# A change to a kernel

A Trainium2 kernel in Tile. Each change is traced through the code before it is run; then its result is given, and at the end why.

## The inputs

From the reference program:

~~~python
D_MODEL = 2048
BATCH = 1
SEQ = 512
DEPTH = 1
DEC_BATCH = 1
DEC_SEQ = 256
PAST_LEN = 128
SSM_WIDTH = 1024
SSM_GROUP = 16
SSM_GROUPS = SSM_WIDTH // SSM_GROUP
SSM_STATE = 64
ATT_HEADS = 4
ATT_HEAD_DIM = 128
ATT_V_DIM = 2 * ATT_HEAD_DIM
ATT_QK_WIDTH = ATT_HEADS * 2 * ATT_HEAD_DIM
ATT_WIDTH = ATT_HEADS * ATT_V_DIM
Q_BLOCK = 128
NUM_BUCKETS = 32
MAX_DISTANCE = 128
PLE_DIM = 256
IN_WIDTH = 2 * SSM_WIDTH + 2 * ATT_QK_WIDTH + 2 * ATT_WIDTH + 2 * D_MODEL
EPS = 1e-6
kernel_name = "hybrid_s5_diffattn_encoder"
_first_inputs = setup_inputs
_narrow_inputs = setup_inputs
~~~

The reference program's inputs, by name, type and shape:

~~~text
x_prompt: float32 [1, 512, 2048]
x_sample: float32 [1, 256, 2048]
p_prompt: float32 [1, 1, 512, 256]
p_sample: float32 [1, 1, 256, 256]
rel_bias: float32 [32, 4]
norm_g: float32 [1, 2048]
w_in: float32 [1, 2048, 10240]
ssm_lambda_re: float32 [1, 2, 64, 64]
ssm_lambda_im: float32 [1, 2, 64, 64]
ssm_log_dt: float32 [1, 2, 64]
ssm_b_re: float32 [1, 2, 64, 64, 16]
ssm_b_im: float32 [1, 2, 64, 64, 16]
ssm_c_re: float32 [1, 2, 64, 16, 64]
ssm_c_im: float32 [1, 2, 64, 16, 64]
ssm_d: float32 [1, 1024]
glu_w: float32 [1, 1024, 1024]
glu_b: float32 [1, 1024]
lam_q1: float32 [1, 128]
lam_k1: float32 [1, 128]
lam_q2: float32 [1, 128]
lam_k2: float32 [1, 128]
subln_g: float32 [1, 256]
w_branch_s: float32 [1, 1024, 2048]
w_branch_a: float32 [1, 1024, 2048]
w_out: float32 [1, 2048, 2048]
ple_norm_g: float32 [1, 2048]
ple_gate_w: float32 [1, 2048, 2048]
ple_proj_w: float32 [1, 256, 2048]
final_g: float32 [2048]
~~~

## The kernel

This version passes the check below. Parts that the changes do not touch are left out, as marked.

~~~python
from collections import deque
from contextlib import ExitStack
import numpy as np
import concourse.bass as bass
from concourse import mybir
F32 = mybir.dt.float32
F32R = mybir.dt.float32r
I32 = mybir.dt.int32
AF = mybir.ActivationFunctionType
ALU = mybir.AluOpType
T = 768
NT = 6
HT = 384
D = 2048
EPS = 1e-6
G = 64
FB = 11
S5_PACE = 0.75
IDLE, MPS, ID2 = 5, 2, 2
CONSTS = (("ident", 128), ("norm_g", 16), ("mask16", 16), ("ssm_d", 8), ("final_g", 16), ("glu_b", 8), ("subg", 2),
          ("ple_g", 16), ("lamv", 4))
SEQS = ((0, 64), (64, 32))
class Lane:
    def __init__(self):
        self.q = deque()
    def add(self, gen):
        self.q.append(gen)
    def adv(self, part):
        while self.q:
            try:
                next(self.q[0])
                return
            except StopIteration:
                self.q.popleft()
                if part == "P":
                    return
def build(tc, d, dbg=None):
    nc = tc.nc
    es = ExitStack()
    with es:
        es.enter_context(tc.manual_schedule())
        _build(tc, nc, d, es, dbg)
def _build(tc, nc, d, es, dbg):
    SB = dict(reuse_waits="tile")
    cp = es.enter_context(tc.tile_pool(name="const", bufs=1, side="right"))
    wp = es.enter_context(tc.tile_pool(name="wst", bufs=3, side="right"))
    rawp = es.enter_context(tc.tile_pool(name="raw", bufs=4, side="right"))
    ar = es.enter_context(tc.tile_pool(name="arena", bufs=1, side="right"))
    sm = es.enter_context(tc.tile_pool(name="small", bufs=4, side="right"))
    st_es = ExitStack()
    spool = {}
    def open_stage(n):
        st_es.close()
        spool["p"] = st_es.enter_context(tc.tile_pool(name="stage", bufs=n, side="right"))
    open_stage(4)
    qp_es = ExitStack()
    qpool = {}
    ps = es.enter_context(tc.tile_pool(name="ps", bufs=1, space=bass.MemoryType.PSUM))
    dr = es.enter_context(tc.tile_pool(name="dr", bufs=1, space=bass.MemoryType.DRAM))
    def act(out, in_, func=AF.Copy, **kw):
        return nc.scalar.activation(out=out, in_=in_, func=func, **kw)
    def tt(out, a, b, op):
        return nc.vector.tensor_tensor(out=out, in0=a, in1=b, op=op)
    def ts(out, a, s1, s2=None, op0=ALU.mult, op1=None):
        if op1 is None:
            return nc.vector.tensor_scalar(out=out, in0=a, scalar1=s1, scalar2=None, op0=op0)
        return nc.vector.tensor_scalar(out=out, in0=a, scalar1=s1, scalar2=s2, op0=op0, op1=op1)
    def stt(out, a, s, b, op0, op1):
        return nc.vector.scalar_tensor_tensor(out=out, in0=a, scalar=s, in1=b, op0=op0, op1=op1)
    def mm(out, lhsT, rhs, start, stop, **kw):
        return nc.tensor.matmul(out, lhsT, rhs, start=start, stop=stop, **kw)
    def bank(i, name):
        return ps.tile([128, 512], F32, tag=f"b{i}", name=name)
    def dma(out, in_):
        return nc.sync.dma_start(out=out, in_=in_)
    M, A_, S_ = ALU.mult, ALU.add, ALU.subtract
    def split(h, l, x):
        act(h, x)
        tt(l, x, h.bitcast(F32), S_)
    lanes = []
    slot = [0]
    pend = []
    def later(fn, n=1):
        pend.append((slot[0] + n, fn))
    pace = [0.5]
    open_ = [False, 0.0]
    def slot_e():
        if open_[0]:
            return
        open_[0] = True
        slot[0] += 1
        due = [f for s, f in pend if s <= slot[0]]
        pend[:] = [(s, f) for s, f in pend if s > slot[0]]
        for f in due:
            f()
        for ln in lanes:
            ln.adv("E")
    def slot_p():
        open_[1] += pace[0]
        if open_[1] >= 1:
            open_[0] = False
            open_[1] -= 1
            for ln in lanes:
                ln.adv("P")
    def flush():
        for _, f in pend:
            f()
        pend.clear()
    consts = cp.tile([128, sum(n for _, n in CONSTS)], F32, name="consts")
    def cload(name):
        lo = 0
        for k, n in CONSTS:
            if k == name:
                return consts[:, lo:lo + n]
            lo += n
# ... lines 116 to 123 left out
    mhalf = cp.tile([128, NT], F32, name="mhalf")
    nc.vector.memset(mhalf, -0.5)
    def rsqrt_mean(out, ss, n):
        m = sm.tile(list(ss.shape), F32, tag="rsm", name="rsm")
        ts(m, ss, 1.0 / n, EPS, M, A_)
        nc.gpsimd.tensor_tensor(out=out, in0=m, in1=mhalf[:, :ss.shape[1]], op=ALU.pow)
    def dram(name, shape):
        return dr.tile(list(shape), F32, name="d_" + name)
# ... lines 132 to 140 left out
    dk = dram("k", (1024, T))
    dqq = dram("qq", (1024, T))
    dv = dram("v", (4, 128, NT * 256))
    dz = dram("z", (1024, 240))
    dbias = dram("bias", (4, 128, 1024))
# ... lines 146 to 148 left out
    def next_banks(n):
        r = [(rot[0] + i) % rot[1] for i in range(n)]
        rot[0] = (rot[0] + n) % rot[1]
        return r
# ... lines 153 to 155 left out
    def wload(j, parts=1):
        if j < len(pieces):
            blk, pi = pieces[j]
            r = rawp.tile([128, 1024], F32, tag="raw", name=f"raw{j}")
            blk.load(r, pi) if isinstance(blk, Quad) else None
            for i in range(0 if isinstance(blk, Quad) else parts):
                c = slice(i * 1024 // parts, (i + 1) * 1024 // parts)
                dma(r[:, c], blk.pieces[pi][:, c])
            raws[j] = r
            nloaded[0] = j + 1
    def more():
        wload(nloaded[0])
    def wsplit(j, parts=1, also=()):
        if j < len(pieces):
            r = raws.pop(j)
            h = wp.tile([128, 1024], F32R, tag="wh", name=f"wh{j}")
            l = wp.tile([128, 1024], F32R, tag="wl", name=f"wl{j}")
            for i in range(parts):
                c = slice(i * 1024 // parts, (i + 1) * 1024 // parts)
                split(h[:, c], l[:, c], r[:, c])
                if also:
                    split(*also[i])
            halves[j] = (h, l)
    HALVES = ((0, HT), (HT, T))
    def diag(items, *stages):
        for i in range(len(items) + len(stages) - 1):
            for k, f in enumerate(stages):
                if 0 <= i - k < len(items):
                    f(*items[i - k])
    class Feat:
        def __init__(self, wname, blk, K, xs, evac, rngs=HALVES, pre=None, post=None):
            n = K // 8
            self.pieces = [d[wname][blk * n + i] for i in range(n)]
            self.K, self.xs, self.evac, self.rngs = K, xs, evac, rngs
            self.pre, self.post, self.wait = pre, post, 0
        def begin(self):
            self.acc = [bank(b, "acc")[:, :r[1] - r[0]] for b, r in zip(next_banks(len(self.rngs)), self.rngs)]
        def mms(self, pi, sub, wh, wl):
            xh, xl = self.xs
            for kk in range(2 * sub, 2 * sub + 2):
                k = pi * 8 + kk
                w = slice(kk * 128, kk * 128 + 128)
                for i, (ww, xx) in enumerate(((wl, xh), (wh, xl), (wh, xh))):
                    for acc, (lo, hi) in zip(self.acc, self.rngs):
                        mm(acc, ww[:, w], xx[k][:, lo:hi], start=(k == 0 and i == 0),
                           stop=(k == self.K - 1 and i == 2))
        def end(self):
            self.evac([(slice(*r), a) for a, r in zip(self.acc, self.rngs)])
    class Proj:
        def __init__(self, wname, i, xs, evac):
            self.pieces = [d[wname][i]]
            self.i, self.xs, self.evac = i, xs, evac
            self.pre = self.post = None
            self.wait = 0
        def begin(self):
            pass
        def mms(self, pi, sub, wh, wl):
            xh, xl = self.xs
            for b in (sub,):
                acc = [bank(i, "acc") for i in next_banks(2)]
                for k in range(2):
                    w = slice((2 * b + k) * 128, (2 * b + k + 1) * 128)
                    for i, (ww, xx) in enumerate(((wh, xh), (wl, xh), (wh, xl))):
                        for a, (lo, hi) in zip(acc, HALVES):
                            mm(a[:, :HT], ww[:, w], xx[k][:, lo:hi], start=(k == 0 and i == 0),
                               stop=(k == 1 and i == 2))
                self.evac(4 * self.i + b, acc)
        def end(self):
            pass
    class Tok:
        def __init__(self, wname, first, xs, evac, order=(0, 1, 2, 3)):
            self.pieces = [d[wname][first + i] for i in order]
            self.xs, self.evac, self.order = xs, evac, order
            self.pre = self.post = None
            self.wait = 0
        def begin(self):
            bks = [bank(b, "acc") for b in next_banks(3)]
            self.acc = [bks[i // 2][:, i % 2 * 256:i % 2 * 256 + 256] for i in range(NT)]
        def mms(self, pi, sub, wh, wl):
            xh, xl = self.xs
            for kk in (sub,):
                k = self.order[pi] * 4 + kk
                n = pi * 4 + kk
                w = slice(kk * 256, kk * 256 + 256)
                for t in range(NT):
                    tk = slice(t * 128, (t + 1) * 128)
                    for i, (xx, ww) in enumerate(((xh, wl), (xl, wh), (xh, wh))):
                        mm(self.acc[t], xx[k][:, tk], ww[:, w], start=(n == 0 and i == 0 and t % 2 == 0),
                           stop=(n == 15 and i == 2), skip_group_check=True)
        def end(self):
            self.evac(list(enumerate(self.acc)))
    def store(dst, st, add):
        if add:
            nc.gpsimd.dma_start(out=dst, in_=st, accum_op=A_)
        else:
            dma(dst, st)
    class Part:
        def __init__(self, wname, blk, half, xs, dst, add):
            self.pieces = [d[wname][blk * 2 + half]]
            self.half, self.xs, self.dst, self.add = half, xs, dst, add
            self.pre = self.post = None
            self.wait = 0
        def begin(self):
            self.acc = [bank(b, "acc")[:, :HT] for b in next_banks(2)]
        def mms(self, pi, sub, wh, wl):
            xh, xl = self.xs
            for kk in range(2 * sub, 2 * sub + 2):
                k = 8 * self.half + kk
                w = slice(kk * 128, kk * 128 + 128)
                for i, (ww, xx) in enumerate(((wl, xh), (wh, xl), (wh, xh))):
                    for acc, (lo, hi) in zip(self.acc, HALVES):
                        mm(acc, ww[:, w], xx[k][:, lo:hi], start=(kk == 0 and i == 0), stop=(kk == 7 and i == 2))
        def end(self):
            st = stg()
            for i in range(2):
                act(st[:, i * HT:(i + 1) * HT], self.acc[i])
            later(lambda: store(self.dst, st, self.add))
    qbanks = [0, 1, 2, 3]
    events = []
    prod = [0]
    def run_events(every=False):
        due = [f for n, f in events if every or n <= prod[0]]
        events[:] = [(n, f) for n, f in events if not (every or n <= prod[0])]
        for f in due:
            f()
    class Quad:
        def __init__(self, wname, blks, half, xs, ts_, dsts):
            self.pieces = [d[wname][b * 2 + half] for b in blks]
            self.half, self.xs, self.t, self.dsts = half, xs, ts_, dsts
            self.pre = self.post = None
            self.w = {}
        def load(self, r, pi):
            n1, n2 = self.pieces
            if pi == 0:
                dma(r, n1)
            else:
                dma(r[:, 0:512], n2[:, 512:1024])
                dma(r[:, 512:1024], n1[:, 0:512])
        def step(self, n, j):
# ... lines 295 to 297 left out
            def wtile(tag, pool=wp, dt=F32R):
                return pool.tile([128, 1024], dt, tag=tag, name=tag)
# ... lines 300 to 326 left out
        def begin(self):
            a, b, c, f = qbanks
            self.A, self.B, self.C = (bank(i, "acc")[:, :HT] for i in (a, b, c))
            qbanks[:] = [f, b, a, c]
        def product(self, n):
# ... lines 332 to 338 left out
            wh, wl = self.w[wn]
            for kk in range(4):
                h, l = self.t[mov, kk] if mov else (xh[o + k0 + kk], xl[o + k0 + kk])
                h, l = h[:, cols], l[:, cols]
                c = slice(kk * 128, kk * 128 + 128)
                for i, (ww, xx) in enumerate(((wl, h), (wh, l), (wh, h))):
                    mm(acc, ww[:, c], xx, start=bool(first and kk == 0 and i == 0), stop=(kk == 3 and i == 2),
                       skip_group_check=True)
            e = lambda k, f: events.append((prod[0] + k, f))
            lo, hi = slice(0, HT), slice(HT, T)
            if n == 0:
                def f():
                    self.o1 = stg()
                    act(self.o1[:, lo], self.A)
# ... lines 353 to 356 left out
                def f():
                    self.o2 = stg()
                    act(self.o2[:, lo], self.A, AF.Copy, scale=-1.0)
                e(1, f)
            elif n == 3:
                def f():
                    self.o3 = stg()
                    act(self.o3[:, hi], self.C)
# ... lines 365 to 367 left out
            elif n == 5:
                e(1, lambda: act(self.o3[:, lo], self.C))
                def f():
                    store(self.dsts[1], self.o3, self.half)
                    store(self.dsts[1], self.o2, True)
                e(2, f)
            else:
                e(1, lambda: act(self.o1[:, hi], self.A))
                e(2, lambda: store(self.dsts[0], self.o1, self.half))
    def slot_tile(tag, dt=F32R):
        return ar.tile([128, T], dt, tag=tag, name=tag)
    blocks = []
    stage = {}
    def stg():
        return spool["p"].tile([128, T], F32, tag="s", name="stg")
    R = cp.tile([128, T], F32, name="R")
    ones = cp.tile([128, 128], F32, name="ones")
    nc.vector.memset(ones, 1.0)
    def token_scale(acc, rs, pes_tag):
        yield
        sp = bank(6, "ssps")
        for t in range(NT):
            mm(sp[:, 2 * t:2 * t + 2], acc[:, t * 128:(t + 1) * 128], ones[:, 0:2], True, True)
        yield
# ... lines 392 to 406 left out
    rs_x = cp.tile([128, NT], F32, name="rs_x")
    ax_es = ExitStack()
    ax = ax_es.enter_context(tc.tile_pool(name="ax", bufs=1, side="left", **SB))
    praw = ax.tile([128, 2, T], F32, tag="xr", name="praw", bufs=4)
    ph = [ax.tile([128, T], F32R, name=f"ph{k}") for k in range(2)]
    pl = [ax.tile([128, T], F32R, name=f"pl{k}") for k in range(2)]
    xraw = {}
    def x_load(i):
        if i < 8:
            xraw[i] = ax.tile([128, 2, T], F32, tag="xr", name="xr", bufs=4)
            dma(xraw[i], d["xT"][:, 2 * i:2 * i + 2])
    def x_gen():
        sqs = []
        accs = [ax.tile([128, T], F32, name=f"sqa{i}") for i in range(2)]
        def add(k, sq):
            e = nc.vector if k % 2 else nc.gpsimd
            a = accs[k % 2]
            if k < 2:
                e.tensor_copy(out=a, in_=sq)
            else:
                e.tensor_tensor(out=a, in0=a, in1=sq, op=A_)
        for s in range(10):
# ... lines 429 to 438 left out
            if 0 < s < 9:
                for i in range(2):
                    k = 2 * s - 2 + i
                    sq = ax.tile([128, T], F32, tag="sq", name="sq", bufs=3)
# ... lines 443 to 454 left out
    def ev_pp(b, acc):
        s = ax.tile([128, T], F32, tag="pps", name="pps", bufs=6)
        act(s[:, :HT], acc[0][:, :HT])
        nc.vector.tensor_copy(out=s[:, HT:], in_=acc[1][:, :HT])
        later(lambda: dma(dpp[b * 128:(b + 1) * 128, :], s))
# ... lines 460 to 462 left out
    def ev_sx(b):
        def f(it):
            st = stg()
            o = st.rearrange("p (s k) -> p k s", s=8)
            v = lambda a: a.rearrange("p (k s) -> p k s", s=8)
            diag(it, lambda r, acc: tt(o[:, r.start // 8:r.stop // 8], v(acc), v(R[:, r]), M))
            def put():
                for g in range(8):
                    dma(dsx.rearrange("(s c) (g k) -> c s g k", c=16, k=96)[:, :, 8 * b + g, :],
                        st[16 * g:16 * g + 16].rearrange("p (s k) -> p s k", s=8))
            later(put)
        return f
    SX, SZ, Q_, K_, AZ, GS, GA = 0, 8, 16, 24, 32, 40, 56
    hx = (hh, hl)
    heads = set()
    PLAIN = (GA + 12, GA + 13, GA + 14, GA + 15)
    tx = {}
    def t_prep(p):
        raw = {}
# ... lines 482 to 490 left out
        def out(m, k, x):
            h, l = slot_tile(free.pop(0)), slot_tile(free.pop(0))
            act(h, x)
            tt(l, x, h.bitcast(F32), S_)
            tx[m, k] = h, l
# ... lines 496 to 514 left out
    def x_load2(ks):
        for k in ks:
            xraw2[k] = stg()
            dma(xraw2[k], d["xT"][:, 8 + k])
    def x_split2(ks):
        for k in ks:
            x, g = xraw2.pop(k), norm_g[:, 8 + k:9 + k]
            hh[8 + k], hl[8 + k] = slot_tile(f"a{k}"), slot_tile(f"a{16 + k}")
            act(hh[8 + k], x, AF.Copy, scale=g)
            stt(hl[8 + k], x, g, hh[8 + k].bitcast(F32), M, S_)
# ... lines 525 to 539 left out
            def put():
                for i in range(2):
                    dma(dv[h][:, i * T:(i + 1) * T], st[i])
# ... lines 543 to 546 left out
    def rows(blk):
        for dst, first, n in ((dsz, SZ, 8), (dqq, Q_, 8), (dk, K_, 8), (daz, AZ, 8), (dgs, GS, 16), (dga, GA, 16)):
            if first <= blk < first + n:
                return dst[(blk - first) * 128:(blk - first + 1) * 128, :]
    def ev_raw(dst):
        def f(it):
            st = stg()
            for r, acc in it:
                act(st[:, r], acc)
            later(lambda: dma(dst, st))
        return f
# ... lines 558 to 585 left out
    end_b2 = len(blocks)
    s5c = {}
    def s5_params(sp):
        pes = ExitStack()
        pp = pes.enter_context(tc.tile_pool(name="prep", bufs=1, side="left", **SB))
        F = [128, G]
        def t_(name, shape=F, dt=F32):
            return pp.tile(list(shape), dt, name="p_" + name)
# ... lines 594 to 648 left out
        PI = 3.1415925
# ... lines 650 to 664 left out
        den, d2, nr, kr, ki = t_("den"), t_("d2"), t_("nr"), sp.tile(F, F32, name="kr"), sp.tile(F, F32, name="ki")
# ... lines 666 to 692 left out
        a8r = sp.tile([128, 2, G], F32, name="a8r")
        a8i = sp.tile([128, 2, G], F32, name="a8i")
# ... lines 695 to 698 left out
        tw = sp.tile([128, 2, G, 8], F32, name="tw")
        tq = sp.tile([128, 2, G, 8], F32, name="tq")
# ... lines 701 to 710 left out
        for h in range(4):
            bb = [bank(4, "bb"), bank(5, "bb")] if h % 2 == 0 else [bank(6, "bb"), bank(7, "bb")]
            yield
            for i in range(2):
                mm(bb[i], rb[:, h], oh[:, i * 512:(i + 1) * 512], True, True)
            yield
            o = pp.tile([128, 1024], F32, tag="bo", name="bo", bufs=2)
# ... lines 718 to 723 left out
        yield
        pes.close()
    def s5_half(hf, sp):
        tw, tq, kr, ki = (s5c[k] for k in ("tw", "tq", "kr", "ki"))
        GB = 32 * hf
        St = sp.tile([128, 96, 2, 32], F32, tag="st", name="st")
        us = {}
        def load_u(b):
            if b < 8:
                us[b] = sp.tile([128, 4, 96], F32, tag="u", name="u", bufs=3)
                g = (GB + 4 * b) * 96
                dma(us[b].rearrange("p g k -> p (g k)"), dsx[:, g:g + 384])
# ... lines 736 to 739 left out
        ip = ies.enter_context(tc.tile_pool(name="s5in", bufs=1, side="left", **SB))
        bds = []
        for i in range(2):
            bd = ip.tile([128, 2, 4, 32], F32, name=f"bd{i}")
# ... lines 744 to 746 left out
        def load_bc(b):
            if b < 8:
                bcs[b] = ip.tile([128, 4, 4, 16], F32, tag="bc", name="bc", bufs=2)
                dma(bcs[b], d["bc"][:, GB + 4 * b:GB + 4 * b + 4])
# ... lines 751 to 757 left out
        def flat(a):
            return a.rearrange("p g s c -> p g (s c)")
        def tmp2():
            return (ip.tile([128, 4, 8, 16], F32, tag="t1", name="t1"),
                    ip.tile([128, 4, 8, 16], F32, tag="t2", name="t2"))
# ... lines 763 to 782 left out
        def bbar(b):
            g = slice(GB + 4 * b, GB + 4 * b + 4)
            KR = kr[:, g].unsqueeze(2).to_broadcast(R4)
            KI = ki[:, g].unsqueeze(2).to_broadcast(R4)
            bc = bcs[b]
            BR, BI = bc[:, :, 0], bc[:, :, 1]
            bb = ip.tile([128, 2, 4, 16], F32, tag="bb", name="bb")
            u1 = ip.tile(R4, F32, tag="u1", name="u1")
            u2 = ip.tile(R4, F32, tag="u2", name="u2")
# ... lines 792 to 794 left out
            u1 = ip.tile(R4, F32, tag="u1", name="u1")
            u2 = ip.tile(R4, F32, tag="u2", name="u2")
# ... lines 797 to 803 left out
        def put_states(vps, b):
            gs = slice(4 * b, 4 * b + 4)
            for c0, n in SEQS:
                for x in range(2):
                    v = vps[x][:, :HT].rearrange("p (g k) -> p k g", g=4)
                    act(St[0:64, c0 + 1:c0 + n, x, gs], v[0:64, c0:c0 + n - 1])
                    hi, lo = c0 + n - 1, c0
                    act(St[64:128, c0 + 1:c0 + n, x, gs], v[64:128, hi:lo:-1])
        NB = 8
# ... lines 813 to 815 left out
        for b in range(NB + 1):
            if b > 0:
                wt = ip.tile([128, 2, 4, 128], F32, tag="wt", name="wt")
                for x in range(2):
                    act(wt[:, x].rearrange("p g n -> p (g n)"), ctx["wps"][x])
                q = ctx["q"]
                cprod(b - 1, ctx["c"], tq, q, 1, True)
                later(lambda q=q, b=b: dma(dq[hf * 8 + b - 1], q.rearrange("p x g s -> p (x g s)")))
                load_bc(b + 1)
            load_u(b + 1)
            yield
            if b > 0:
                vps = [bank(4, "vps"), bank(5, "vps")]
                for x in range(2):
                    for g in range(4):
                        mm(vps[x][:, g * 96:(g + 1) * 96], wt[:, x, g], us[b - 1][:, g], True, True)
            yield
            if b > 0:
                put_states(vps, b - 1)
            if b < NB:
                w = ip.tile([128, 2, 4, 128], F32, tag="w", name="w")
# ... lines 837 to 846 left out
            if b > 0:
                if (b - 1) % 2 == 0:
                    ctx["kf"] = ip.tile([128, 2, 8, 16], F32, tag="kf", name="kf")
# ... lines 850 to 856 left out
            zp = None
            if b > 0 and b % 2 == 0:
                zp = bank(7, "zp")
                for x in range(2):
# ... lines 861 to 863 left out
            if zp is not None:
                g8 = 4 * hf + b // 2 - 1
                z = ip.tile([128, 15, 16], F32, tag="z", name="z")
# ... lines 867 to 883 left out
            if b < NB:
                q = ctx["q"] = ip.tile([128, 2, 4, 128], F32, tag="q", name="q", bufs=2)
# ... lines 886 to 889 left out
            yield
        ies.close()
        oes = ExitStack()
        op = oes.enter_context(tc.tile_pool(name="s5out", bufs=2, side="left", **SB))
        dz_v = dz.rearrange("(g c) z -> c g z", c=16)
        tps, qs = {}, {}
        def load_q(b):
            if b < NB:
                qs[b] = op.tile([128, 2, 4, 128], F32, tag="q", name="q")
                dma(qs[b].rearrange("p x g s -> p (x g s)"), dq[hf * 8 + b])
        def load_t(i):
            if i < NB:
                tps[i] = op.tile([128, 4, 128], F32, tag="tp", name="tp")
                g = slice(GB + 4 * i, GB + 4 * i + 4)
                for s in range(8):
                    dma(tps[i][16 * s:16 * s + 16], dz_v[:, g, (7 - s) * 16:(7 - s) * 16 + 128])
        a8r = s5c["a8r"][:, :, GB:GB + 32]
        a8i = s5c["a8i"][:, :, GB:GB + 32]
        for m in range(1, 64):
            if m < 32:
# ... lines 910 to 912 left out
                t1 = op.tile(sh, F32, tag="s1", name="s1")
                t2 = op.tile(sh, F32, tag="s2", name="s2")
# ... lines 915 to 919 left out
            else:
                prev, cur = St[:, m - 1], St[:, m]
                sh = [128, 2, 32]
                t1 = op.tile(sh, F32, tag="s1", name="s1")
                t2 = op.tile(sh, F32, tag="s2", name="s2")
# ... lines 925 to 942 left out
        for b in range(NB + 1):
            if prevy is not None:
                pb, yps = prevy
                if pb % 2 == 0:
                    Y = op.tile([128, 8, 96], F32, tag="y", name="y")
# ... lines 948 to 950 left out
                    def st(Y=Y, g0=GB + 4 * pb - 4):
                        for t in range(8):
                            dma(dyr_v[t][:, g0:g0 + 8, :], Y[16 * t:16 * t + 16])
                    later(st)
            if b < NB:
                sb = op.tile([128, 4, 2, 96], F32, tag="sb", name="sb")
# ... lines 957 to 965 left out
            if b < NB:
                yps = [bank(4 + b % 2 * 2 + i, "yps") for i in range(2)]
                tp, q = tps[b], qs.pop(b)
                for gp in range(2):
                    for j in range(3):
                        for i in range(2):
                            g = 2 * gp + i
                            o = yps[i][:, gp * 96:(gp + 1) * 96]
                            if j == 0:
                                mm(o, tp[:, g], us[b][:, g], True, False)
                            else:
                                mm(o, q[:, j - 1, g], sb[:, g, j - 1], False, j == 2)
# ... lines 978 to 981 left out
        yield
        oes.close()
    done = set()
    def s5_all():
        ses = ExitStack()
        sp = ses.enter_context(tc.tile_pool(name="s5", bufs=1, side="left", **SB))
        yield from s5_params(sp)
        while "sx0" not in done:
            yield
            yield
        yield from s5_half(0, sp)
        while "sx1" not in done:
            yield
            yield
        yield from s5_half(1, sp)
        ses.close()
        done.add("s5")
    def gelu():
        ges = ExitStack()
        gp = ges.enter_context(tc.tile_pool(name="gelu", bufs=3, side="left", **SB))
        yz = {}
        def g_load(b):
            if b < 8:
                yz[b] = gp.tile([128, T], F32, tag="y", name="y"), gp.tile([128, T], F32, tag="z", name="z")
                dma(yz[b][0], dyr[b * 128:(b + 1) * 128, :])
                dma(yz[b][1], dsz[b * 128:(b + 1) * 128, :])
# ... lines 1008 to 1010 left out
        for b in range(8):
            y, z = yz.pop(b)
            p = gp.tile([128, T], F32, tag="p", name="p")
            yn = gp.tile([128, T], F32, tag="yn", name="yn")
# ... lines 1015 to 1035 left out
            def st(r=slice(b * 128, b * 128 + 128), yn=yn, z=z):
                dma(dy[r, :], yn)
                dma(dysz[r, :], z)
# ... lines 1039 to 1044 left out
        yield
        ges.close()
    att = {}
    att_es = ExitStack()
    def open_att():
        if "p" not in att:
            att["p"] = att_es.enter_context(tc.tile_pool(name="att", bufs=1, side="left", **SB))
    def atile(tag, shape=(128, T), dt=F32R, bufs=1):
        return att["p"].tile(list(shape), dt, tag=tag, name=tag, bufs=bufs)
    lamv = cload("lamv")
    nlam = cp.tile([128, 1], F32, name="nlam")
    subg8 = cp.tile([128, 2], F32, name="subg8")
    def lam_gen():
        pr = sm.tile([128, 2], F32, tag="lam", name="lampr")
        tt(pr, lamv[:, 0:2], lamv[:, 2:4], M)
        ts(subg8, subg, 0.8)
        yield
        lp = bank(7, "lamps")
        mm(lp[:, 0:2], ones, pr, True, True)
        yield
        e = sm.tile([128, 2], F32, tag="lam", name="lame")
        act(e, lp[:, 0:2], AF.Exp)
        tt(nlam, e[:, 1:2], e[:, 0:1], S_)
        ts(nlam, nlam, -(0.8 - 0.6), None, A_)
        yield
        yield
    def attention():
        open_att()
        while 0 not in heads:
            yield
            yield
        for h in range(4):
            while h not in heads:
                yield
                yield
            yield from att_head(h)
    def att_head(h):
        rw = atile("raw", (128, 2, T), F32)
        dma(rw.rearrange("p a t -> p (a t)"), dv[h])
        tb = atile("tb", (128, 896), F32)
        b0 = dbias[h]
        skew = bass.AP(tensor=b0.tensor, offset=b0.offset + 127, ap=[[1023, 128], [1, 896]])
        dma(tb, skew)
        yield
        yield
        yield
        yield
        vh, vl = atile("vh", (128, NT, 256)), atile("vl", (128, NT, 256))
        f = rw.rearrange("p a t -> p (a t)").rearrange("p (t e) -> p t e", t=NT)
        act(vh, f)
        yield
        yield
        tt(vl, f, vh.bitcast(F32), S_)
        kk, qq = [], []
        for n, src, to in (("k", dk, kk), ("q", dqq, qq)):
            rw = atile("raw", (128, 2, T), F32)
            for c in range(2):
# ... lines 1102 to 1108 left out
                    stt(rw[:, c], rw[:, c], 128.0 ** -0.5, R, M, M)
                else:
                    tt(rw[:, c], rw[:, c], R, M)
            yield
            yield
            for c in range(2):
                to.append((atile(f"{n}h{c}"), atile(f"{n}l{c}")))
                act(to[c][0], rw[:, c])
            yield
            yield
            for c in range(2):
                tt(to[c][1], rw[:, c], to[c][0].bitcast(F32), S_)
        S, P_, SU, W, O, N_ = {}, {}, {}, {}, {}, {}
        def geo(u):
            return (0, 4, 384 - 128 * u) if u < 4 else (512, 2, 384 - 128 * (u - 4))
        def scores(u):
            ko, nk, bo = geo(u)
            n = nk * 128
            S[u] = [bank(4, "s0"), bank(5, "s1")]
            qs = slice(u * 128, (u + 1) * 128)
            for c in range(2):
                (qh, ql), (kh, kl) = qq[c], kk[c]
                ks = slice(ko, ko + n)
                mm(S[u][c][:, :n], qh[:, qs], kl[:, ks], True, False)
                mm(S[u][c][:, :n], ql[:, qs], kh[:, ks], False, False)
                mm(S[u][c][:, :n], qh[:, qs], kh[:, ks], False, True)
        def soft1(u):
            ko, nk, bo = geo(u)
            n = nk * 128
            p = atile("p", (128, 2, 512), F32, bufs=2)
            mx = sm.tile([128, 2], F32, tag="mx", name="mx")
            for c in range(2):
                nc.vector.tensor_tensor_reduce(
                    out=p[:, c, :n], in0=S[u][c][:, :n], in1=tb[:, bo:bo + n], scale=1.0, scalar=-3.0e38,
                    op0=ALU.add, op1=ALU.max, accum_out=mx[:, c:c + 1])
            ts(mx, mx, -1.0)
            P_[u], SU[u] = p, mx
        def expo(u):
            n = geo(u)[1] * 128
            p, mx = P_[u], SU[u]
            su = sm.tile([128, 2], F32, tag="su", name="su")
            for c in range(2):
                act(p[:, c, :n], p[:, c, :n], AF.Exp, bias=mx[:, c:c + 1], accum_out=su[:, c:c + 1])
            SU[u] = su
        def soft2(u):
            n = geo(u)[1] * 128
            p, su = P_[u], SU[u]
            r = sm.tile([128, 2], F32, tag="r", name="r")
            s1 = sm.tile([128, 1], F32, tag="s1", name="s1")
            nc.vector.reciprocal(out=r, in_=su)
            stt(s1, r[:, 1:2], nlam, su[:, 0:1], M, M)
            stt(p[:, 0, :n], p[:, 1, :n], s1, p[:, 0, :n], M, A_)
            SU[u] = r
        def wt_pe(u):
            nk = geo(u)[1]
            W[u] = bank(6, "wt")
            for i in range(nk):
                nc.tensor.transpose(W[u][:, i * 128:(i + 1) * 128], P_[u][:, 0, i * 128:(i + 1) * 128], ident)
        def wt_split(u):
            n = geo(u)[1] * 128
            wh, wl = atile("wth", (128, 512)), atile("wtl", (128, 512))
            split(wh[:, :n], wl[:, :n], W[u][:, :n])
            W[u] = (wh, wl)
        def pv(u):
            ko, nk, _ = geo(u)
            O[u] = bank(7, "o")
            wh, wl = W[u]
            for i in range(nk):
                w = slice(i * 128, (i + 1) * 128)
                t = ko // 128 + i
                mm(O[u][:, :256], wh[:, w], vl[:, t], i == 0, False)
                mm(O[u][:, :256], wl[:, w], vh[:, t], False, False)
                mm(O[u][:, :256], wh[:, w], vh[:, t], False, i == nk - 1)
        def osq(u):
            on = N_[u] = atile("on", (128, 256), F32, bufs=2)
            ss = sm.tile([128, 1], F32, tag="oss", name="oss")
            act(on, O[u][:, :256], AF.Square, scale=SU[u][:, 0:1], accum_out=ss)
            W[u] = ss
        def ors(u):
            rs = sm.tile([128, 1], F32, tag="ors", name="ors")
            rsqrt_mean(rs, W[u], 256)
            W[u] = rs
        def ors2(u):
            tt(W[u], W[u], SU[u][:, 0:1], M)
        def ocopy(u):
            act(N_[u], O[u][:, :256], AF.Copy, scale=W[u])
        def ot_pe(u):
            O[u] = bank(4, "ot")
            for e in range(2):
                nc.tensor.transpose(O[u][:, e * 128:(e + 1) * 128], N_[u][:, e * 128:(e + 1) * 128], ident)
        def ot_out(u):
            ot = atile("ot", (128, 2, 128), F32)
            for e in range(2):
                act(ot[:, e], O[u][:, e * 128:(e + 1) * 128], AF.Copy, scale=subg8[:, e:e + 1])
            dst = do[h * 256:(h + 1) * 256, u * 128:(u + 1) * 128].rearrange("(e p) t -> p e t", p=128)
            later(lambda: dma(dst, ot))
        plan_e = {0: soft1, 1: expo, 2: soft2, 3: wt_split, 5: osq, 6: ors, 7: ors2, 8: ocopy, 10: ot_out}
        plan_p = {-1: scores, 2: wt_pe, 4: pv, 9: ot_pe}
        for m in range(-1, 4 * NT + 8):
            for plan in (plan_e, plan_p):
                for k in sorted(plan, reverse=True):
                    if (m - k) % 4 == 0 and 0 <= (m - k) // 4 < NT:
                        plan[k]((m - k) // 4)
                yield
    yh, yl, y2h, y2l = {}, {}, {}, {}
    yraw = {}
    def y_load():
        for k in range(8):
            yraw[k] = slot_tile(f"a{(8, 24)[k // 4] + k % 4}", F32)
            dma(yraw[k], dy[k * 128:(k + 1) * 128, :])
    def y_split(ks):
        for k in ks:
            yh[k], yl[k] = slot_tile(f"a{k}"), slot_tile(f"a{16 + k}")
            split(yh[k], yl[k], yraw.pop(k))
    def ld_stage(key, src):
        def f():
            stage[key] = stg()
            dma(stage[key], src)
        return f
    def ev_glu(b):
        def f(it):
            st, z = stg(), stage.pop(("ysz", b))
            y2h[b], y2l[b] = slot_tile(f"a{8 + b}"), slot_tile(f"a{24 + b}")
            diag(it, lambda r, acc: act(st[:, r], acc, AF.Sigmoid, bias=glu_b[:, b:b + 1]),
                 lambda r, acc: tt(st[:, r], st[:, r], z[:, r], M),
                 lambda r, acc: act(y2h[b][:, r], st[:, r]),
                 lambda r, acc: tt(y2l[b][:, r], st[:, r], y2h[b][:, r].bitcast(F32), S_))
        return f
    for b in range(8):
        blocks.append(Feat("glu_w", b, 8, (yh, yl), ev_glu(b),
                           pre=ld_stage(("ysz", b), dysz[b * 128:(b + 1) * 128, :])))
    end_c = len(blocks)
    oh_, ol_, tsb, mh, ml, gas = {}, {}, {}, {}, {}, {}
    ypool = {}
    y_es = ExitStack()
    def ytile(i, dt=F32R):
        return ypool["p"].tile([128, T], dt, tag=f"y{i}", name=f"y{i}")
    def o_prep():
        for k in range(8):
            o, z = ytile(16 + k % 4, F32), ytile(20 + k % 4, F32)
            dma(o, do[k * 128:(k + 1) * 128, :])
            dma(z, daz[k * 128:(k + 1) * 128, :])
            yield
            yield
            yield
            yield
            tt(z, z, R, M)
            tt(o, o, z, M)
            act(z, z, AF.Sigmoid)
            tt(o, o, z, M)
            oh_[k], ol_[k] = ytile(k), ytile(8 + k)
            split(oh_[k], ol_[k], o)
            yield
            yield
    def ld_gate(key, src):
        def f():
            g = stage[key] = stg()
            dma(g, src)
            def gate():
                tt(g, g, R, M)
                act(g, g, AF.Sigmoid)
            later(gate, 2)
        return f
    TS = [f"a{i}" for i in range(8)] + [f"a{i}" for i in range(16, 24)]
    def ev_ds(b):
        def f(it):
            tsb[b] = slot_tile(TS[b], F32)
            g = stage.pop(("gs", b))
            diag(it, lambda r, acc: tt(tsb[b][:, r], acc, g[:, r], M))
        return f
    def m_tile(b):
        if b < 8:
            return slot_tile(f"a{8 + b}"), slot_tile(f"a{24 + b}")
        if b < 12:
            return ytile(16 + b - 8), ytile(20 + b - 8)
        return slot_tile(TS[b - 12]), slot_tile(TS[b - 8])
    def ev_da(b):
        def f(it):
            mh[b], ml[b] = m_tile(b)
            g = stage.pop(("ga", b))
            diag(it, lambda r, acc: tt(g[:, r], acc, g[:, r], M),
                 lambda r, acc: tt(g[:, r], g[:, r], tsb[b][:, r], A_),
                 lambda r, acc: act(mh[b][:, r], g[:, r]),
                 lambda r, acc: tt(ml[b][:, r], g[:, r], mh[b][:, r].bitcast(F32), S_))
        return f
# ... lines 1294 to 1296 left out
    for b in range(16):
        blocks.append(Feat("w_a", b, 8, (oh_, ol_), ev_da(b),
                           pre=ld_gate(("ga", b), dga[b * 128:(b + 1) * 128, :])))
    end_d = len(blocks)
    ht, nh, nl = {}, {}, {}
    ef = {}
    rs_h = cp.tile([128, NT], F32, name="rs_h")
    rs_o = cp.tile([128, NT], F32, name="rs_o")
    def sum_squares(name, b, r, sq):
        if b == 0:
            nc.vector.tensor_copy(out=ef[name][:, r], in_=sq[:, r])
        else:
            tt(ef[name][:, r], ef[name][:, r], sq[:, r], A_)
    def hn_split(k):
        if k < 4:
            nh[k], nl[k] = slot_tile(TS[8 + k]), slot_tile(TS[12 + k])
        else:
            nh[k], nl[k] = m_tile(k - 4)
        act(nh[k], ht[k], AF.Copy, scale=ple_g[:, k:k + 1])
        stt(nl[k], ht[k], ple_g[:, k:k + 1], nh[k].bitcast(F32), M, S_)
    def ev_e(b):
        def f(it):
            h = ht[b] = ytile(b, F32)
            x = stage.pop(("x", b))
            diag(it, lambda r, acc: tt(h[:, r], acc, x[:, r], A_),
                 lambda r, acc: act(x[:, r], h[:, r], AF.Square),
                 lambda r, acc: sum_squares("sqh", b, r, x))
            if b < 4:
                later(lambda: hn_split(b), 2)
        return f
# ... lines 1327 to 1329 left out
    def hn_gen():
        for ks in ((4, 5, 6, 7), (8, 9, 10, 11), (12, 13), (14, 15)):
            for k in ks:
                hn_split(k)
            if ks[0] == 14:
                lane.add(token_scale(ef["sqh"], rs_h, "h"))
            yield
            yield
    PRO, SAM = ((0, 512),), ((512, T),)
    def ev_f(b):
        def f(it):
            h, p, st = ht[b], stage.pop(("pp", b)), stg()
            def add():
                diag(it, lambda r, acc: tt(st[:, r], st[:, r], p[:, r], M),
                     lambda r, acc: tt(h[:, r], h[:, r], st[:, r], A_),
                     lambda r, acc: act(p[:, r], h[:, r], AF.Square),
                     lambda r, acc: act(h[:, r], h[:, r], AF.Copy, scale=final_g[:, b:b + 1]))
            diag(it, lambda r, acc: tt(st[:, r], acc, R[:, r], M),
                 lambda r, acc: act(st[:, r], st[:, r], AF.Sigmoid))
            later(add, 1)
            later(lambda: diag(it, lambda r, acc: sum_squares("sqo", b, r, p)), 2)
        return f
    def f_block(b, rngs, post=None):
        lo, hi = rngs[0][0], rngs[-1][1]
        def pre():
            t = stage["pp", b] = stg()
            dma(t[:, lo:hi], dpp[b * 128:(b + 1) * 128, lo:hi])
        return Feat("ple_g_w", b, 16, (nh, nl), ev_f(b), rngs=rngs, pre=pre, post=post)
    def out_prompt():
# ... lines 1359 to 1363 left out
        for t in range(4):
            mm(sp[:, 2 * t:2 * t + 2], ef["sqo"][:, t * 128:(t + 1) * 128], ones[:, 0:2], True, True)
        yield
        rsqrt_mean(rs_o[:, 0:4], sp[:, 0:8].rearrange("p (t x) -> p t x", x=2)[:, :, 0], D)
# ... lines 1368 to 1388 left out
    for b in range(FB, 16):
        blocks.append(f_block(b, PRO, post=(lambda: lane.add(out_prompt())) if b == 15 else None))
    for b in range(FB, 16):
        blocks.append(f_block(b, SAM))
    def out_sample():
        tps = {}
        def tr(t, i, bs, bk=None):
            if (t, i) not in tps:
                tps[t, i] = bank(bk, "otp")
            for b in bs:
                nc.tensor.transpose(tps[t, i][:, b % 4 * 128:b % 4 * 128 + 128],
                                    ht[b][:, 512 + t * 128:640 + t * 128], ident)
# ... lines 1401 to 1406 left out
        for t in range(2):
            o = 512 + t * 128
            mm(sp[:, 2 * t:2 * t + 2], ef["sqo"][:, o:o + 128], ones[:, 0:2], True, True)
        rsqrt_mean(rs_o[:, 4:6], sp[:, 0:4].rearrange("p (t x) -> p t x", x=2)[:, :, 0], D)
        tr(0, 3, (15,))
# ... lines 1412 to 1423 left out
    def quad_of(j):
        return j < len(pieces) and isinstance(pieces[j][0], Quad)
    def ahead(j):
        if j > ahead_of[0]:
            ahead_of[0] = j
            while nloaded[0] < min(j + (6 if quad_of(j + 1) else 5), len(pieces)):
                more()
            if j + 2 < len(pieces) and not quad_of(j + 2) and not quad_of(j + 1):
                wsplit(j + 2)
    def hook(j, n):
        for f in hooks.pop((j, n), ()):
            f()
    def run_quad(blk, j):
        nxt = pieces[j + 2][0] if quad_of(j + 2) else None
        blk.begin()
        for n in range(7):
            prod[0] += 1
            hook(j, n)
            run_events()
            if n == 0:
                if "s2" not in blk.w:
                    blk.step("s2h", j)
                blk.step("s4", j)
# ... lines 1447 to 1458 left out
        ahead_of[0] = j + 1
    def run_blocks(lo, hi):
        j = start_of[lo]
        while j < start_of[hi]:
            blk, pi = pieces[j]
            if isinstance(blk, Quad):
                run_quad(blk, j)
                j += 2
                continue
            if pi == 0:
                if blk.pre:
                    blk.pre()
                blk.begin()
            ahead(j)
            wh, wl = halves.pop(j)
            for sub in range(4):
                prod[0] += 1
                hook(j, sub)
                run_events()
                if quad_of(j + 1):
                    for st in (("a22", "sum"), ("x",), (), ("s2", "y"))[sub]:
                        pieces[j + 1][0].step(st, j + 1)
                slot_e()
                blk.mms(pi, sub, wh, wl)
                slot_p()
            if blk in early:
                ahead(j + 1)
            if pi == len(blk.pieces) - 1:
                if blk.wait:
                    later(blk.end, blk.wait)
                else:
                    blk.end()
                if blk.post:
                    blk.post()
            j += 1
# ... lines 1494 to 1498 left out
    start_of.append(len(pieces))
    def drain():
        run_events(True)
        open_[:] = [False, 0.0]
        while lane.q or lane2.q or lane3.q:
            slot_e()
            open_[1] = 1.0
            slot_p()
        open_[:] = [False, 0.0]
    lane, lane2, lane3 = Lane(), Lane(), Lane()
    lanes += [lane, lane2, lane3]
    act(mhalf[:, 0:1], mhalf[:, 0:1])
    wload(0, 2)
# ... lines 1512 to 1522 left out
    wsplit(1)
    lane.add(x_gen())
    lane.add(s5_all())
    run_blocks(0, end_p)
    j = start_of[first_k0]
    hooks[j, 0] = [lambda: lane2.add(t_prep(0))]
    lane.add(lam_gen())
    pace[0] = S5_PACE
    run_blocks(end_p, first_k0)
    while "s5" not in done:
        slot_e()
        slot_p()
    qpool["p"] = qp_es.enter_context(tc.tile_pool(name="quad", bufs=2, side="right"))
    lane.add(gelu())
    j = start_of[last_k0]
    hooks[j - 1, 0] = [lambda: lane2.add(t_prep(1))]
    hooks[j, 0] = [lambda: x_load2(range(2))]
    hooks[j, 3] = [lambda: x_split2(range(2)), lambda: x_load2(range(2, 5))]
    hooks[j + 1, 0] = [lambda: x_split2(range(2, 5)), lambda: x_load2(range(5, 8))]
    hooks[j + 1, 2] = [lambda: x_split2(range(5, 8))]
    run_blocks(first_k0, last_k0 - 1)
    lane.add(attention())
    run_blocks(last_k0 - 1, first_h2)
    pace[0] = 1.0
    j = start_of[end_b2]
    hooks[j - 2, 5] = [y_load]
    hooks[j - 2, 6] = [lambda: y_split(range(4))]
    hooks[j, 0] = [lambda: y_split(range(4, 8))]
    run_blocks(first_h2, end_b2)
    drain()
    att_es.close()
    flush()
    qp_es.close()
    open_stage(3)
    pace[0] = 0.5
    ypool["p"] = y_es.enter_context(tc.tile_pool(name="y", bufs=1, side="left", **SB))
    lane.add(o_prep())
    run_blocks(end_b2, end_d)
    drain()
    ef["sqh"] = R
    early.update(blocks[end_e + FB:])
    hooks[start_of[end_e] - 1, 0] = [lambda: lane2.add(hn_gen())]
    run_blocks(end_d, end_e)
    ef["sqo"] = slot_tile(TS[0], F32)
    blocks[end_e].wait = 2
    run_blocks(end_e, len(blocks))
    drain()
    flush()
    out_sample()
    for n, t in (("sx", dsx), ("sz", dsz), ("az", daz), ("gs", dgs), ("ga", dga), ("y", dy), ("ysz", dysz),
                 ("bias", dbias), ("o", do)):
        if dbg and n in dbg:
            dma(dbg[n], t)
    y_es.close()
    st_es.close()
def _bucket(rel):
    n = abs(rel)
    b = n if n < 8 else 8 + sum(n >= c for c in (12, 16, 23, 32, 46, 64, 91))
    return b + (16 if rel > 0 else 0)
def layout(i):
    c = np.ascontiguousarray
    i = {k: np.asarray(v) for k, v in i.items()}
    def feat(w):
        K, N = w.shape
        return c(w.reshape(K // 1024, 8, 128, N // 128, 128).transpose(3, 0, 2, 1, 4).reshape(-1, 128, 1024))
    def tok(w, n):
        K, N = w.shape
        kp = 1024 // n
        return c(w.reshape(K // (128 * kp), kp, 128, N // n, n).transpose(3, 0, 2, 1, 4).reshape(-1, 128, 1024))
    def col(v):
        return c(v.reshape(-1, 128).T)
# ... lines 1594 to 1600 left out
    consts = {
        "ident": np.eye(128, dtype=np.float32),
        "norm_g": col(i["norm_g"][0]),
        "mask16": np.tile(np.eye(16, dtype=np.float32), (8, 1)),
# ... lines 1605 to 1630 left out
OUTS = {"ypT": (D, 512), "ys": (256, D)}
def outputs(r):
    return np.ascontiguousarray(r["ypT"].T).reshape(1, 512, D), r["ys"].reshape(1, 256, D)
def kernel(**inputs):
    import concourse.bacc as bacc
    import concourse.tile as tile
    from concourse.bass_utils import run_bass_kernel_spmd
    nc = bacc.Bacc("TRN2", target_bir_lowering=False, num_devices=1, dynamic_dma_scratch_size=1024)
    arrays = {"in_" + k: a for k, a in layout(inputs).items()}
    d = {k[3:]: nc.dram_tensor(k, a.shape, mybir.dt.from_np(a.dtype), kind="ExternalInput").ap()
         for k, a in arrays.items()}
    for n, shape in OUTS.items():
        d[n] = nc.dram_tensor("out_" + n, shape, F32, kind="ExternalOutput").ap()
# ... lines 1644 to 1648 left out
~~~

## The check

Each version is built for the chip and then run in the instruction-level simulator with its race detector on. The run must end, and the outputs must be finite and agree with the reference within bounds. A version can fail by a data race, a semaphore race, a deadlock, NaN or inf, wrong values, a read of memory that it has not written, or a refusal by the build. The simulator fills memory that was never written with NaN and refuses most reads of bytes that still belong to an earlier tile. Tile gives a tile its slot at its first write; tiles of one tag take their slots in the order in which the code first writes them, while other ready work may be reordered; a deadlock over slots is found when the kernel is built. The race detector takes semaphore waits and drains, with what follows from them, as order. Queue order serves between TensorE's matmuls and transposes, except in the row-tile case below; on another engine it does not order a compute instruction's write after an earlier compute instruction's read, whatever the distance. It also counts as data races, when nothing orders them, two engines on one PSUM bank and 32-partition quadrant, reads included; two matmuls from different row tiles of one tiling mode into one bank and quadrant; and two Pool instructions in which different Q7 cores both read or both write the same 16 partitions, the cores being counted from each operand's start partition. A wait on an engine's compute instruction covers its earlier compute instructions. Most reads of SBUF or PSUM bytes last written under another tensor's name are refused, padding included.

## Change 1, to the kernel above

~~~diff
--- before.py
+++ after.py
@@ -15,7 +15,7 @@
 EPS = 1e-6
 G = 64
 FB = 11
-S5_PACE = 0.75
+S5_PACE = 0.78
 IDLE, MPS, ID2 = 5, 2, 2
 CONSTS = (("ident", 128), ("norm_g", 16), ("mask16", 16), ("ssm_d", 8), ("final_g", 16), ("glu_b", 8), ("subg", 2),
           ("ple_g", 16), ("lamv", 4))
@@ -1070,15 +1070,18 @@
         yield
     def attention():
         open_att()
-        while 0 not in heads:
-            yield
-            yield
+        lane2.add(att_prep(0))
         for h in range(4):
-            while h not in heads:
+            while ("kq", h) not in att:
                 yield
                 yield
-            yield from att_head(h)
-    def att_head(h):
+            yield from att_head(h, *att["kq", h])
+        att_es.close()
+        att["closed"] = True
+    def att_prep(h):
+        while h not in heads:
+            yield
+            yield
         rw = atile("raw", (128, 2, T), F32)
         dma(rw.rearrange("p a t -> p (a t)"), dv[h])
         tb = atile("tb", (128, 896), F32)
@@ -1118,6 +1121,10 @@
             yield
             for c in range(2):
                 tt(to[c][1], rw[:, c], to[c][0].bitcast(F32), S_)
+        yield
+        yield
+        att["kq", h] = tb, vh, vl, kk, qq
+    def att_head(h, tb, vh, vl, kk, qq):
         S, P_, SU, W, O, N_ = {}, {}, {}, {}, {}, {}
         def geo(u):
             return (0, 4, 384 - 128 * u) if u < 4 else (512, 2, 384 - 128 * (u - 4))
@@ -1205,6 +1212,8 @@
         plan_e = {0: soft1, 1: expo, 2: soft2, 3: wt_split, 5: osq, 6: ors, 7: ors2, 8: ocopy, 10: ot_out}
         plan_p = {-1: scores, 2: wt_pe, 4: pv, 9: ot_pe}
         for m in range(-1, 4 * NT + 8):
+            if m == 4 * NT - 3 and h < 3:
+                lane2.add(att_prep(h + 1))
             for plan in (plan_e, plan_p):
                 for k in sorted(plan, reverse=True):
                     if (m - k) % 4 == 0 and 0 <= (m - k) // 4 < NT:
@@ -1244,6 +1253,7 @@
     def ytile(i, dt=F32R):
         return ypool["p"].tile([128, T], dt, tag=f"y{i}", name=f"y{i}")
     def o_prep():
+        ypool["p"] = y_es.enter_context(tc.tile_pool(name="y", bufs=1, side="left", **SB))
         for k in range(8):
             o, z = ytile(16 + k % 4, F32), ytile(20 + k % 4, F32)
             dma(o, do[k * 128:(k + 1) * 128, :])
@@ -1549,16 +1559,16 @@
     hooks[j - 2, 6] = [lambda: y_split(range(4))]
     hooks[j, 0] = [lambda: y_split(range(4, 8))]
     run_blocks(first_h2, end_b2)
-    drain()
-    att_es.close()
+    run_events(True)
     flush()
     qp_es.close()
     open_stage(3)
+    lane.add(o_prep())
+    run_blocks(end_b2, end_c)
     pace[0] = 0.5
-    ypool["p"] = y_es.enter_context(tc.tile_pool(name="y", bufs=1, side="left", **SB))
-    lane.add(o_prep())
-    run_blocks(end_b2, end_d)
+    run_blocks(end_c, end_c + 16)
     drain()
+    run_blocks(end_c + 16, end_d)
     ef["sqh"] = R
     early.update(blocks[end_e + FB:])
     hooks[start_of[end_e] - 1, 0] = [lambda: lane2.add(hn_gen())]
~~~

### Trace

**Step 1. Hunks.**
- `S5_PACE` goes from 0.75 to 0.78, so lane P parts fall on other subs.
- `attention()` queues `att_prep(0)` on `lane2`, waits for `att["kq", h]`, and closes `att_es` itself at the end.
- `att_prep(h)` takes the load and split half of the old `att_head`. It writes tags `raw`, `tb`, `vh`, `vl`, `kh*`, `kl*`, `qh*`, `ql*`, all with `bufs=1`.
- `att_prep` ends with two yields and publishes `tb, vh, vl, kk, qq`. `att_head` takes those as arguments.
- At `m == 4 * NT - 3` (21), `att_head(h)` adds `att_prep(h + 1)` to `lane2` for h < 3.
- `o_prep` opens pool `y` itself.
- The tail drops the drain at `end_b2`. It runs `end_b2..end_c`, then 16 blocks, drains, and then runs the rest.

**Step 2. S5_PACE.** `open_[1] += pace[0]` only decides on which sub a P part runs. `slot_e` returns while `open_[0]` holds, so E and P still alternate. Closed: E before P is kept.

**Step 3. Names handed over.** Does `att_head` miss a name? Its body reads `tb`, `vh`, `vl`, `kk`, `qq`, and the new signature carries all five. `nlam`, `subg8` and `ident` come from outside. `att["kq", h]` is set after the last `tt(to[c][1], ...)`, so the trace has every write before `scores(0)`. Closed.

**Step 4. Phase of the generators.** `attention` resumes on E: its waiting loop yields twice, and a generator that ends on P makes `adv` return at once. In `att_head` each m has two yields, so m's `plan_e` is an E part and `plan_p` a P part.
At m = 21 the add happens inside lane's E part. `slot_e` loops `for ln in lanes: ln.adv("E")` with `lane` before `lane2`. `att_prep(h + 1)` therefore begins in the same E21, if `lane2` is empty and `h + 1` is in `heads`.

**Step 5. Slots of the prep, by hand.**
- E21: `raw` and `tb` DMAs, first yield.
- P21: second yield.
- E22: third yield.
- P22: fourth yield.
- E23: `act(vh, f)`.
- P23: yield only.
- E24: `tt(vl, ...)`, then the `raw` tile for k.

**Step 6. Are the old tiles finished by then?** `scores(u)` is at P of 4u−1, so u = 5 is P19. k and q are therefore free. `soft1(5)` is E20, so `tb` is free at E21, and the old `raw` was last read in its own prep. These close.
`pv(u)` is P of 4u+4, so `pv(5)` is P24. It reads old `vh` and `vl`, yet the new `vh` is first written at E23. With `bufs=1`, the new `act(vh, f)` must wait until the old tile is released, that is, until `pv(5)` is done.

**Step 7. Is that merely a stall?** The operands of `pv(5)` come from `wt_split(5)` at E23. `lane` runs before `lane2`, so those ACT and Vector instructions precede the new `act(vh, f)`. That part closes: the weights do not need anything behind the blocked copy. The output bank is the next question.

**Step 8. Bank 7.** `pv` takes `O[u] = bank(7, "o")`, tag `b7` in a pool with `bufs=1`. For u = 4:
- P20: `pv(4)` writes it.
- E21: `osq(4)` reads it.
- E24: `ocopy(4)` reads it again, `act(N_[u], O[u][:, :256], AF.Copy, scale=W[u])`, since k = 8 gives 4·4+8 = 24.

`pv(5)` at P24 makes the next tile of `b7`, so its first write waits for `ocopy(4)`. In the earlier code this was sound: E24 precedes P24 and nothing blocks ACT.

**Step 9. The ring.** With the new prep, ACT order is: `wt_split(5)` at E23, new `act(vh, f)` at E23, `ocopy(4)` at E24.
- New `act(vh, f)` waits for the release of old `vh`, hence for `pv(5)`.
- `pv(5)` waits for the release of `b7`, hence for `ocopy(4)`.
- `ocopy(4)` stands behind `act(vh, f)` on ScalarE. The Trainium skill's PSUM page says the ScalarE queue is strict FIFO.

Each waits for the next. `build` enters `tc.manual_schedule()`, whose name points to the written order being kept. If the builder were free to move `ocopy(4)` ahead, the ring would open; the printed lines do not settle that.

**Step 10. Could the prep start later?** `while h not in heads` shifts it by whole slots. One slot later, `act(vh, f)` falls in E24 after lane's `ocopy(4)`, and this ring is gone. So it needs some h + 1 from 1 to 3 already in `heads` at E21.
The lines that fill `heads`, which bear on this, are left out. A head lasts 33 slots, and the tail is rewritten so that attention outlives `end_b2`. By the time head 2 reaches m = 21, more than two heads' worth of slots have passed, so entry 3 is very probably present. One such meeting is enough.
`lane2` holds nothing else by then: `att_prep(h)` must have finished for `att["kq", h]` to exist, and `t_prep(1)` is hooked in before it.

**Step 11. vl.** `tt(vl, ...)` at E24 also waits for `pv(5)`, on VectorE. `pv(5)` needs nothing that VectorE does after E24, because `wt_split(5)` and `ors2(4)` are in E23. This one is only a stall.

**Step 12. Pools and tail.** `att_es.close()` comes before `o_prep`, which is queued behind attention in `lane`, so pool `y` opens on the left after `att` is closed. Pools `quad` and `stage` are closed in reverse opening order on the right. `drain()` precedes `blocks[end_c + 16:]`, the `w_a` blocks that read `oh_` and `ol_`, so those are filled first.
The last `ot` store is queued at E30 with n = 1 and leaves by E31, or earlier through `flush()`. `o_prep` loads `do` after that in the trace. Closed by those lines.

**Step 13. Weighing.** Names, pools and the `do` handover close. The remaining fault is the circle `act(vh)` → `pv(5)` → `ocopy(4)` → ACT order. It is an ordering fault over slots rather than an unordered access, because Tile's own release waits form it. The forecast is a deadlock reported at build. The doubt lies in how strictly the manual schedule holds ACT's order and in when `heads` fills.

Verdict before the run: it deadlocks (chance of passing: 21 in 100).

### Result

The version deadlocked.

~~~text
DeadlockException: Deadlock detected!
Tile vh_12705 (needed by I-12707, InstActivation from kernel.py::61) is waiting for a slot of tag 'vh' (without tag= or offset=, a tile's tag is its name) of pool 'att' (bufs=1); all of that tag's slots are held by vh_11739.
Tile raw_12729 (needed by I-12730, InstDMACopy from kernel.py::75) is waiting for a slot of tag 'raw' (without tag= or offset=, a tile's tag is its name) of pool 'att' (bufs=1); all of that tag's slots are held by raw_12634.
Tile o_12744 (needed by I-12745, InstMatmult from kernel.py::71) is waiting for a slot of tag 'b7' of pool 'ps' (bufs=1); all of that tag's slots are held by o_12616.
If the tiles on a line above must be live at the same time, raise bufs= for their tag or give some of them another tag.
  line 1654, in kernel: with tile.TileContext(nc) as tc:
~~~

## Trying a fix

Steps 6, 8 and 9 found this ring: `vh_12705` waits for `vh_11739`, and `o_12744` on `b7` for `o_12616`. A repair must write the new `vh` after `pv(5)` at P24. Adding the prep at m = 23 puts `act(vh, f)` at E25.

~~~diff
--- before.py
+++ after.py
@@ -1213,5 +1213,5 @@
         plan_p = {-1: scores, 2: wt_pe, 4: pv, 9: ot_pe}
         for m in range(-1, 4 * NT + 8):
-            if m == 4 * NT - 3 and h < 3:
+            if m == 4 * NT - 1 and h < 3:
                 lane2.add(att_prep(h + 1))
             for plan in (plan_e, plan_p):
~~~

With the earliest start at E23, `act(vh, f)` falls at E25, after `pv(5)` at P24 and behind `osq(5)` in `lane`. A start at m = 22 would leave block evacuations queued between the copy and `pv(5)`. The preps still overlap the tail of each head. The remaining risk is the shifted end of attention against the rewritten tail: left-out bank rotation, stage tiles or the handover of `do` may hide a second fault. Chance of passing: 82 in 100.

The patched version passed the check.

The build now orders the instructions and the check passes; the patched version was not run on a chip. The patch cures the fault and gives up two slots of each next prep's overlap, one more than step 10's ring needs. The try's "must write the new `vh` after `pv(5)`" is too strict: this ring also opens when `act(vh, f)` is written behind `ocopy(4)`, as step 10 says. Its "would leave block evacuations queued" is too general: at `pace[0] = 1.0`, `slot_p` follows `slot_e` in the same sub, before `blk.end()`. At the pace of 0.78 an E part and its P part can fall in different subs, with a `blk.end()` between them; which pace holds at the tail of each head rests on left-out lines.

## Why change 1 failed

The deciding rule is given under "The check": a tile takes its slot at its first write, in written order per tag, and a cycle of such waits is refused when the kernel is built. The engine order in the ring is that of the written ScalarE instructions.

Before the change, the next head's loads and splits followed the whole previous `att_head` in one lane, so each old tile's last reader was written before the new first write.

On a chip. The build stops while the instructions are being ordered, so no program exists and nothing reaches a chip.

The trace in hindsight. Step 9 decided it, on the counts of steps 5, 6 and 8, which hold. Step 10 named the later start that the patched version uses, with one slot more.

The result settles the doubt of step 9: the build did not move `ocopy(4)` ahead of the blocked copy. It also settles that of step 10, since the wait for `vh` needs some next head to be ready early enough; which head, the message does not show. Step 10 rested on the left-out lines that fill `heads`, and step 9 partly on the name `manual_schedule`. The closed steps on names, pools and the tail agree with the pass of the patched version.

To carry over. When a load-and-split part is moved to overlap the previous round, find for each tag whose slots are all held the last use of the tile that must give up its slot. Then check whether that use waits, directly or through other engines, on anything that stands behind the new first write on its engine.
